# A change to a kernel

A Trainium2 kernel in raw Bass. Each change is traced through the code before it is run; then its result is given, and at the end why.

## The inputs

From the reference program:

~~~python
D_MODEL = 2048
BATCH = 1
SEQ = 256
DEPTH = 2
MEM_LEN = 256
HEAD_DIM = 128
MIX_W = D_MODEL
MEM_HEADS = 4
MEM_W = MEM_HEADS * HEAD_DIM
POOL_W = MIX_W - MEM_W
POOL_WINDOWS = (2, 4, 8, 16)
POOL_GROUPS = len(POOL_WINDOWS)
POOL_GC = POOL_W // POOL_GROUPS
NSA_W = MIX_W - MEM_W
NSA_HEADS = NSA_W // HEAD_DIM
NSA_KV_HEADS = 4
NSA_GROUP = NSA_HEADS // NSA_KV_HEADS
NSA_KV_W = NSA_KV_HEADS * HEAD_DIM
CMP_LEN = 32
CMP_STRIDE = 16
CMP_HID = 256
SEL_LEN = 64
SEL_TOPK = 16
WINDOW = 512
Q_CHUNK = 32
ROT_DIM = HEAD_DIM // 4
ROPE_THETA = 500000.0
NORM_EPS = 1e-6
FORCE_SCORE = 1e4
NEG_INF = -1e30
DEPTH_2 = 1
CHUNK = 64
Q_BLOCK = 128
HEAD_DIM_2 = 64
N_HEADS_DIFF = D_MODEL // (4 * HEAD_DIM_2)
N_HEADS_SB = D_MODEL // (4 * HEAD_DIM_2)
N_HEADS_CH = D_MODEL // (4 * HEAD_DIM_2)
DIFF_WIDTH = N_HEADS_DIFF * 2 * HEAD_DIM_2
SB_WIDTH = N_HEADS_SB * HEAD_DIM_2
CH_WIDTH = N_HEADS_CH * HEAD_DIM_2
MIX_WIDTH = DIFF_WIDTH + SB_WIDTH + CH_WIDTH
LEFT_CHUNKS = 8
def setup_inputs(seed=0):
    out = dict(first_inputs(seed))
    for name, value in second_inputs(seed + 1).items():
        if name != "x":
            out[name + "_2"] = value
    return out
def setup_inputs(seed=0):
    import zlib
    import numpy as np
    out = dict(_drawn_inputs(seed))
    spreads = {}
    factors = {'mem_norm_g': 8.0,
     'kv_norm_g': 5.76,
     'lambda_q2_2': 8.0,
     'lambda_k2_2': 7.136,
     'diff_subln_2': 2.77,
     'sb_norm_2': 2.828,
     'ch_norm_2': 2.772,
     'conv_b_2': 7.008,
     'cmp_pe': 5.885,
     'lambda_q1_2': 64.0,
     'lambda_k1_2': 8.0,
     'ffn_norm_2': 3.381}
    for name, (base, spread) in spreads.items():
        noise = np.random.default_rng([zlib.crc32(name.encode()), seed]).standard_normal(out[name].shape)
        drawn = base * np.exp(spread * noise) if base else spread * noise
        out[name] = jnp.asarray(drawn.astype(out[name].dtype))
    for name, factor in factors.items():
        out[name] = (out[name] * factor).astype(out[name].dtype)
    return out
~~~

## The kernel

This version passes the check below. Parts that the changes do not touch are left out, as marked.

~~~python
from contextlib import ExitStack
import math
import numpy as np
import concourse.bass as bass
from concourse import mybir
F32 = mybir.dt.float32
F32R = mybir.dt.float32r
I32 = mybir.dt.int32
BF16 = mybir.dt.bfloat16
ALU = mybir.AluOpType
ACT = mybir.ActivationFunctionType
AX = mybir.AxisListType
D = 2048
T = 256
KT = 16
UW = 1024
NS = 4
NR = 3
NTOT = 699
WINS = (2, 4, 8, 16)
# ... lines 21 to 23 left out
for _n, _w in (("ng0", 16), ("ng1", 16), ("mg0", 16), ("mg1", 16), ("kvg", 16), ("fing", 16), ("attng", 16),
               ("ffng", 16), ("fin2g", 16), ("pscale", 12), ("cw0", 44), ("cw1", 44), ("cw2", 44), ("cb", 44),
               ("subln", 1), ("sbn", 4), ("chn", 4), ("pe", 64)):
    VEC[_n] = _off
    _off += _w
# ... lines 29 to 35 stand in the diff
NCON = _off
_off = 0
for _n, _w in (("blk", 128), ("tri", 128), ("sbn", 384), ("sbm", 384)):
    CON[_n] = _off
    _off += _w
NCON2 = _off
_off = 0
for _n, _w in (("dd", 384), ("chm", 256)):
    CON[_n] = _off
    _off += _w
NCON3 = _off
def constants():
    c = [np.zeros((128, w), np.float32) for w in (NCON, NCON2, NCON3)]
    def put(n, a):
        which = 1 if n in ("blk", "tri", "sbn", "sbm") else 2 if n in ("dd", "chm") else 0
        c[which][:a.shape[0], CON[n]:CON[n] + a.shape[1]] = a
# ... lines 52 to 57 stand in the diff
    put("cm", diag)
    k = np.arange(256)[None, :]
    q1 = 128 + p
    dd = np.where(k // 64 <= q1 // 64, np.abs(q1 - k), 1e34)
    put("dd", np.concatenate([dd[:, 128:], dd], 1))
    put("chm", np.where(k // 64 <= q1 // 64, 0.0, NEG))
    ok = p < k
    put("sbn", np.where(np.concatenate([ok, ok[:, :128]], 1), 0.0, NEG))
    put("sbm", np.concatenate([ok, ok[:, :128]], 1).astype(np.float32))
# ... lines 67 to 70 left out
    put("ipool", np.tile(np.concatenate([np.float32(1) / np.minimum(np.arange(1, 17), w).astype(np.float32) for w in WINS]), (128, 1)))
# ... lines 72 to 94 left out
    for _ in range(2):
# ... lines 96 to 109 left out
    def wait_ge(self, name, value):
        if self.met.get(name, 0) < value:
            self.e.wait_ge(self.sems[name], value)
            self.met[name] = value
# ... lines 114 to 116 left out
    def start(self, steps):
        self.on.append(steps)
    def tick(self):
        for steps in list(self.on):
# ... lines 121 to 127 left out
def later(n, steps):
    for _ in range(n):
        yield
    yield from steps
class Plan:
    def __init__(self, A):
        self.A = A
        self.units, self.end, self.bank, self.out, self.half, self.zb = [], {}, {}, {}, {}, []
        self.takes = 0
        self.counts = {"out": 0, "out_act": 0}
        self.between = iter(())
    def unit(self, ap, n):
        self.units.append((ap, n))
    def take(self, tile):
        self.bank[tile] = ("g", self.takes % 2)
        self.takes += 1
    def close(self, tile, by="out"):
        self.end[tile] = len(self.units)
# ... lines 146 to 152 left out
    def tile(self, tile, units):
        self.take(tile)
        for i, u in enumerate(units):
            self.unit(*u)
            if i == len(units) - 1:
                self.close(tile)
            self.step()
# ... lines 160 to 170 left out
        for i, (tile, _) in enumerate(tiles):
# ... lines 172 to 184 left out
                self.tile((name, j) if n == len(order) - 1 else (name, "part", m, j), [units(j)[m]])
        for j in range(early, KT):
            self.tile((name, j), units(j))
    def compress(self):
        for w in range(2):
            for _ in range(3):
                yield
            for m in range(8):
                self.unit(self.A["cw1"][8 * w + m], 1024)
                self.zb.append(len(self.units))
# ... lines 195 to 201 stand in the diff
            yield
            if w == 0:
                yield
def plan(A):
    P = Plan(A)
# ... lines 207 to 214 left out
    def pool_group(g):
# ... lines 216 to 220 left out
        P.unit(A["wpool"][g, :, 768:1152], 384)
# ... lines 222 to 225 left out
    for g in range(4):
        if g < 3:
            u_group(g + 1)
# ... lines 229 to 237 stand in the diff
        P.tile(("kw", j), P.halves("wkv", 12 + j))
    P.pair("vs", "wvs")
    P.pair("vw", "wvw")
    for _ in P.between:
# ... lines 242 to 244 left out
    P.tile("gate", [(A["bgate"][0], 576)])
# ... lines 246 to 279 left out
class Memory:
    def __init__(self, nc, ctx):
        def alloc(stack, name, shape, dt=F32):
            return stack.enter_context(nc.sbuf_tensor("s_" + name, shape, dt))
# ... lines 284 to 291 stand in the diff
        self.GFA = fix("gfa", [128, 16])
        self.ACC = [fix(f"acc{i}", [128, T]) for i in range(2)]
        self.PSQ = [fix(f"psq{i}", [128, T]) for i in range(2)]
        self.RB = [fix(f"rb{i}", [128, T]) for i in range(2)]
        self.RC = [fix(f"rc{i}", [128, 2]) for i in range(2)]
        self.NW = fix("nw", [128, T])
        self.CW = fix("cw", [128, 2])
        self.IDB = fix("idb", [128, 128], BF16)
# ... lines 300 to 304 left out
        self.ZT = [fix(f"zt{i}", [128, T]) for i in range(2)]
        self.ET = [fix(f"et{i}", [128, T]) for i in range(2)]
# ... lines 307 to 309 left out
        self.PSS = ctx.enter_context(nc.psum_tensor("pss", [128, 2, 512], F32))
        self.PST = ctx.enter_context(nc.psum_tensor("pst", [128, 2, 512], F32))
        self.PSO = [ctx.enter_context(nc.psum_tensor(f"pso{i}", [128, 512], F32)) for i in range(2)]
# ... lines 313 to 317 left out
        self.COS = alloc(kv, "cos", [32, T])
        self.SIN = alloc(kv, "sin", [32, T])
# ... lines 320 to 336 left out
        l1, l1c, l1p = (ExitStack() for _ in range(3))
# ... lines 338 to 343 left out
        self.KCMP = alloc(l1, "kcmp", [128, 4, 32])
        self.VCMP = alloc(l1, "vcmp", [128, 128])
        self.RT = alloc(l1, "rt0", [32, 2, T])
        self.RTC = alloc(l1, "rtc", [32, 2, 32])
# ... lines 348 to 354 stand in the diff
        self.QM1 = alloc(l1, "qm1", [128, 4, T])
        self.PCT = alloc(l1, "pct", [128, 3, T])
        self.PCS = alloc(l1p, "pcs", [128, 2, 3, 4, 32])
# ... lines 358 to 386 left out
    def con(self, n, w, rows=128):
        return self.C[0:rows, CON[n]:CON[n] + w]
    def con2(self, n, w):
        return self.C2[:, CON[n]:CON[n] + w]
# ... lines 391 to 397 stand in the diff
    return lambda k: (R[:, 0, k, :], R[:, :, k, :], R[:, 1, k, :])
def tensor_program(e, S, P, M):
    w, side, done = Waits(e, S), Side(), [0]
    held = {}
    ident, ones = M.con("ident", 128), M.ONE[:, :]
    def vacant(*banks):
        for b in banks:
            if b in held:
                w.wait_ge(*held[b])
    def unit():
        done[0] += 1
        side.tick()
    def three(o, wh, wl, x, first, last):
        xh, xl = x
        e.matmul(o, wh, xh, start=first, stop=False)
        e.matmul(o, wh, xl, start=False, stop=False)
        return e.matmul(o, wl, xh, start=False, stop=last)
    def ready(name, base=0):
        return lambda k: w.wait_ge(name + "l", base + k + 1)
    def b_unit(o, nk, k0, first, last, x, ready, mw=128):
        c = done[0]
        r = c % NR
        w.wait_ge("wl", c + 1)
        for kk in range(nk):
            ws = slice(kk * mw, kk * mw + mw)
            ready(k0 + kk)
            xh, xx, _ = x(k0 + kk)
            begin, end = first and kk == 0, last and kk == nk - 1
# ... lines 426 to 431 left out
    def tile(t, x, ready, sizes=(8, 8), k0=0, mw=128):
        bank = P.bank[t]
        vacant(bank)
        held[bank] = P.out[t]
        k = k0
        for n, nk in enumerate(sizes):
            b_unit(M.product(bank)[0:mw, :], nk, k, n == 0, n == len(sizes) - 1, x, ready, mw)
            k += nk
            if n == len(sizes) - 1:
                assert done[0] + 1 == P.end[t], t
            unit()
    def group(tiles, x, ready, hook=None):
# ... lines 444 to 452 left out
    def pair(t, x, ready):
# ... lines 454 to 457 left out
        for u in range(8):
            c = done[0]
            r = c % NR
            w.wait_ge("wl", c + 1)
            steps = [(kk, i) for i in range(2) for kk in range(2)] if u == 7 else [(kk, i) for kk in range(2) for i in range(2)]
            for n, (kk, i) in enumerate(steps):
# ... lines 464 to 466 left out
                ts, ws = slice(128 * i, 128 * i + 128), slice(512 * kk, 512 * kk + 512)
# ... lines 468 to 475 left out
    def residual(name, x, ready, order=(0, 1), early=4, sizes=(8, 8)):
# ... lines 477 to 479 left out
                tile((name, j) if n == len(order) - 1 else (name, "part", m, j), x, ready, (sizes[m],), at[m])
# ... lines 481 to 504 left out
    def mem_norm():
        for _ in range(9):
            yield
        w.wait_ge("sqm", KT)
# ... lines 509 to 511 left out
    def lam():
        for _ in range(14):
# ... lines 514 to 516 left out
        e.matmul(M.PSO[0][:, 0:2], ones[0:64, :], M.LAM[:, 4:6], start=True, stop=True).then_inc(S["lam_mm"], 1)
# ... lines 518 to 531 left out
        for _ in range(4):
# ... lines 533 to 544 left out
    def pool_group(g):
        for i in range(3):
            tile(("z", 3 * g + i), H0, ready("h0"))
        for a, nt in ((0, 2), (2, 1)):
            c = done[0]
            r = c % NR
            w.wait_ge("wl", c + 1)
            w.wait_ge("rpl", g + 1)
            for i in range(a, a + nt):
                bank = ("t", 0) if i == 2 else ("o", i)
                o = M.PST[:, 0, 0:T] if i == 2 else M.PSO[i][:, 0:T]
                vacant(bank)
                for k in range(3):
                    ws = slice(((i - a) * 3 + k) * 128, ((i - a) * 3 + k + 1) * 128)
# ... lines 559 to 569 left out
    def compress():
        for v in range(2):
            for _ in range(3):
                yield
            vacant(("t", 0))
            for m in range(8):
                c = done[0]
                r = c % NR
                w.wait_ge("wl", c + 1)
                w.wait_ge("zbl", 8 * v + m + 1)
# ... lines 580 to 601 stand in the diff
            w.wait_ge("htl", v + 1)
            vacant(("o", 0))
            for k in range(2):
                ws = slice(k * 128, k * 128 + 128)
                hh, hl = M.HT[:, 0, k, :], M.HT[:, 1, k, :]
                o = M.PSO[0][:, 0:128]
                if v == 0:
                    x = three(o, M.WH[:, r, ws], M.WL[:, r, ws], (hh, hl), k == 0, k == 1)
                else:
                    e.matmul(o, hh, M.WH[:, r, ws], start=(k == 0), stop=False)
                    e.matmul(o, hh, M.WL[:, r, ws], start=False, stop=False)
                    x = e.matmul(o, hl, M.WH[:, r, ws], start=False, stop=(k == 1))
            x.then_inc(S["units"], 1)
            done[0] += 1
            held["o", 0] = ("cmp", v + 1)
# ... lines 617 to 628 stand in the diff
        vacant(("s", 0), ("s", 1))
        w.wait_ge("rp_c", 11)
        w.wait_ge(*P.out["q", 11])
        for t in range(2):
            for h in range(12):
                o = (t * 12 + h) * 16
                m = e.matmul(M.PSS[:, 0, o:o + 15], M.QN[:, h, t * 128:t * 128 + 128], M.KCMP[:, h // 3, 0:15], start=True, stop=True)
# ... lines 636 to 647 left out
    def nsa_head(h):
        n, g, rr = HEAD["nsa"] + h, h // 3, h % 3
        vacant(("s", 0), ("s", 1))
        w.wait_ge("rp_c", 11)
        for i, K in enumerate((M.KS, M.KW)):
# ... lines 653 to 659 left out
        for _ in range(4):
# ... lines 661 to 686 left out
    def head_norm(n, mat, width, fast=False):
        o = M.PSO[n % 2]
        w.wait_ge("hn_sq", n + 1)
        e.matmul(o[:, T:2 * T], mat, M.ZT[n % 2][:, :], start=True, stop=True).then_inc(S["hn_mm"], 1)
# ... lines 691 to 701 left out
        for _ in range(4):
# ... lines 703 to 739 left out
        for _ in range(6):
# ... lines 741 to 781 left out
        for _ in range(5):
# ... lines 783 to 801 left out
    H, Y = both(M.RH), both(M.RY)
# ... lines 803 to 810 left out
    w.wait_ge("sqx", KT)
# ... lines 812 to 831 left out
    residual("wo0", Y, y0)
    def kv_hook():
        w.wait_ge("sqk", KT)
# ... lines 835 to 843 stand in the diff
    pair("vs", H, ready("kv"))
    pair("vw", H, ready("kv"))
    side.drain()
# ... lines 847 to 853 stand in the diff
            cmp_scores()
        if j == 3:
            cmp_transposes()
    for h in range(12):
        tile(("zq", h), Y, ready("h1"))
        side.start(nsa_head(h))
    for j in range(4):
        tile(("zm", 1, j), Y, ready("h1"))
        side.start(mem_head(1, j))
    residual("wo1", H, y1, early=8)
    def eff_hook():
        w.wait_ge("sqc1", KT)
        w.wait_ge("sqc2", KT)
# ... lines 867 to 887 left out
    def ffn_hook():
        w.wait_ge("sqf", KT)
# ... lines 890 to 903 left out
def scalar_program(e, S, P, M):
    w, side, done = Waits(e, S), Side(), [0]
    def split():
        c = done[0]
        if c >= NTOT:
            return
        done[0] += 1
        n = P.units[c][1]
# ... lines 912 to 918 stand in the diff
            split()
    def tables():
        e.preload_act_table_set("natural_log_exp_and_others")
    def high(R, j, src, gain, name):
        e.activation(R[:, 0, j, :], src, ACT.Copy, scale=gain).then_inc(S[name + "h"], 1)
    def rsqrt(n, dst, src, eps):
        i = NORM[n]
        w.wait_ge("nr_mm", i + 1)
        e.activation(dst, src, ACT.Ln, scale=1.0 / D, bias=M.EPS[:, eps:eps + 1]).then_inc(S["nr_act"], 1)
        w.wait_ge("nr_act", 2 * i + 1)
        e.activation(dst, dst, ACT.Exp, scale=-0.5).then_inc(S["nr_act"], 1)
# ... lines 930 to 933 left out
    def v_tile(t, dst, rc):
        w.wait_ge("units", P.end[t, 1])
        e.activation(dst, M.product(P.bank[t, 1])[:, :], ACT.Copy, scale=M.RC[rc][:, 1:2]).then_inc(S["out_act"], 1)
# ... lines 937 to 941 left out
    def put_y(y, R, j):
        w.wait_ge("y_w", y + 1)
        e.activation(R[:, 0, j, :], M.YT[y % 2][:, :], ACT.Copy).then_inc(S["y_hi"], 1)
    def silu(*t):
        i = ZAT[t]
        yield
        w.wait_ge(*P.out[t])
# ... lines 949 to 955 stand in the diff
        for j in range(8, KT):
            w.wait_ge("l_mem3" if j < 12 else "l_mem4", 16)
# ... lines 958 to 960 left out
    def mem1():
        for j in range(KT):
# ... lines 963 to 965 left out
        for _ in range(9):
# ... lines 967 to 971 left out
    def x_high():
        w.wait_ge("units", P.end[("mv", 0), 1])
# ... lines 974 to 977 left out
    def setup():
        for _ in range(6):
            yield
        w.wait_ge("trig", 1)
        e.activation(M.COS[:, :], M.PR[:, :], ACT.Sin).then_inc(S["sin"], 1)
        for _ in range(6):
            yield
        w.wait_ge("trig", 2)
        e.activation(M.SIN[:, :], M.PR[:, :], ACT.Sin).then_inc(S["sin"], 1)
# ... lines 987 to 990 left out
        e.activation(M.LV[:, 0:2], M.PSO[0][:, 0:2], ACT.Exp).then_inc(S["lam_act"], 1)
    def mem_head(l, j):
# ... lines 993 to 1004 left out
        for _ in range(3):
# ... lines 1006 to 1009 left out
        e.activation(pt[j % 2][:, 0:512], M.PST[:, 0, :], ACT.Copy).then_inc(S["at_pt"], 1)
# ... lines 1011 to 1013 left out
    def rp_split(g):
        w.wait_ge("win", g + 1)
        if g >= 2:
            w.wait_ge("units", P.end["wp", 3 * g - 4])
        e.activation(M.RP[g % 2][:, 0, :, :], M.PP[(1, 0, 1, 0)[g]][:, :, :], ACT.Copy).then_inc(S["rph"], 1)
# ... lines 1019 to 1039 left out
    def compress():
        for v in range(2):
            def zb(m):
                Z = (M.KC, M.VC)[v]
                w.wait_ge("zz", 3)
                w.wait_ge(*P.out[("kc", "vc")[v], 3])
                if m >= 3:
                    w.wait_ge("units", P.zb[8 * v + m - 3])
                elif v:
                    w.wait_ge("units", P.zb[7])
                for i in range(4):
                    l = 4 * m + i
                    x = e.activation(M.zb(m, 0, i), Z[:, :, l:l + 16 * 14 + 1:16], ACT.Identity, bias=M.vec("pe", 32 * v + l))
                x.then_inc(S["zbh"], 1)
            yield
            zb(0)
            yield
            zb(1)
            yield
            for m in range(8):
                if m + 2 < 8:
                    zb(m + 2)
# ... lines 1062 to 1074 stand in the diff
                yield
                yield
    def gates():
        yield
        w.wait_ge("gt_mm", 1)
        e.activation(M.GT[:, :, :].rearrange("p t c -> p (t c)"), M.PSO[1][:, 0:72], ACT.Exp, scale=-1.0).then_inc(S["gt_act"], 1)
# ... lines 1081 to 1086 left out
    def cmp_copies():
# ... lines 1088 to 1090 left out
        e.activation(pf[:, 512:768], M.PST[:, 1, 0:256], ACT.Copy).then_inc(S["pct"], 1)
    def nsa_head(h):
# ... lines 1093 to 1103 left out
        for _ in range(3):
# ... lines 1105 to 1107 left out
        e.activation(M.PT1[h % 2][:, :].rearrange("p (a b) -> p a b", a=2), M.PST[:, :, 0:384], ACT.Copy).then_inc(S["at_pt"], 1)
        for _ in range(3):
# ... lines 1110 to 1117 left out
    def square(n):
        w.wait_ge("l2_o", n + 1)
        w.wait_ge("z_d", 32)
        if n >= 2:
            w.wait_ge("hn_mm", n - 1)
        e.activation(M.ZT[n % 2][:, :], M.PSO[n % 2][:, 0:T], ACT.Square).then_inc(S["hn_sq"], 1)
    def head_rsqrt(n, dim, eps):
# ... lines 1125 to 1128 left out
        e.activation(r, M.PSO[n % 2][:, T:2 * T], ACT.Ln, scale=1.0 / dim, bias=M.EPS[:, eps:eps + 1]).then_inc(S["hn_act"], 1)
        w.wait_ge("hn_act", 2 * n + 1)
        e.activation(r, r, ACT.Exp, scale=-0.5).then_inc(S["hn_act"], 1)
    def ch_pair(p):
# ... lines 1133 to 1140 left out
        for _ in range(3):
# ... lines 1142 to 1145 left out
        e.activation(M.PT2[:, :].rearrange("p (a b) -> p a b", a=2), M.PST[:, :, 0:384], ACT.Copy).then_inc(S["l2_pt"], 1)
# ... lines 1147 to 1154 left out
    def sb_pair(p):
# ... lines 1156 to 1161 left out
        e.activation(sc[:, :, :], M.PSS[:, :, 0:384], ACT.Abs).then_inc(S["sb_act"], 1)
        yield
        w.wait_ge("sb_act", 3 * p + 1)
        e.activation(sc[:, :, :], sc[:, :, :], ACT.Exp, scale=-1.0).then_inc(S["sb_act"], 1)
# ... lines 1166 to 1168 left out
        for _ in range(4):
# ... lines 1170 to 1180 left out
    def diff_head(h):
# ... lines 1182 to 1192 left out
        for _ in range(4):
# ... lines 1194 to 1196 left out
        e.activation(M.PT2[:, 0:384], M.PST[:, 0, 0:384], ACT.Copy).then_inc(S["l2_pt"], 1)
# ... lines 1198 to 1207 left out
    def hidden(j):
# ... lines 1209 to 1213 left out
        e.activation(M.CV[j % 2][:, :], M.GG[j % 2][:, :], ACT.Identity, scale=M.vec("cw2", j), bias=M.vec("cb", j)).then_inc(S["ff_c"], 1)
# ... lines 1215 to 1221 left out
        w.wait_ge("units", P.end["wo2", KT - 1] if hv == 0 else P.end[("wd", 0), KT - 1])
        e.activation(M.HID[:, 0, i, :], M.HH[j % 2][:, :], ACT.Copy).then_inc(S["hidh"], 1)
    def times_g(j):
# ... lines 1225 to 1229 left out
        e.activation(M.X[:, j, :], M.X[:, j, :], ACT.Copy, scale=M.vec("fin2g", j)).then_inc(S["xg"], 1)
# ... lines 1231 to 1270 left out
    def post_kv(j):
        w.wait_ge(*P.out["wo0", j])
        w.wait_ge("units", P.end["z", 11])
        high(M.RH, j, M.X[:, j, :], M.vec("kvg", j), "kv")
    residual("wo0", post_kv)
    nxt(3)
    tables()
    norm_rows("kv", 0, 0)
    side.start(kv_norm())
# ... lines 1280 to 1287 stand in the diff
    v_pair("vw", M.VW[:, 1, :], 1, "kv_c")
    side.drain()
    nxt(24)
# ... lines 1291 to 1306 left out
    def post_c(j):
        w.wait_ge(*P.out["wo1", j])
        w.wait_ge("gfa", 1)
        w.wait_ge("units", P.end["zm", 1, 3])
# ... lines 1311 to 1330 left out
    def post_f(j):
        w.wait_ge(*P.out["wo2", j])
        w.wait_ge("units", P.end["ka", 7])
# ... lines 1334 to 1362 left out
def vector_program(e, S, P, M):
    w, side, done, chained = Waits(e, S), Side(), [0], [0]
    def split():
        c = done[0]
        if c >= NTOT:
            return
# ... lines 1369 to 1375 stand in the diff
            split()
    def chain(ins):
        ins.then_inc(S["dve"], 1)
# ... lines 1379 to 1381 left out
    def low(R, j, src, gain, name):
        w.wait_ge(name + "h", j + 1)
        e.scalar_tensor_tensor(R[:, 1, j, :], src, gain, R[:, 0, j, :].bitcast(F32), ALU.mult, ALU.subtract).then_inc(S[name + "l"], 1)
    def refine(n, r, src, tmp, add):
        i = NORM[n]
        w.wait_ge("nr_act", 2 * i + 2)
        e.scalar_tensor_tensor(tmp, src, add, r, ALU.add, ALU.mult).then_inc(S["nr_dve"], 1)
# ... lines 1389 to 1391 left out
        e.scalar_tensor_tensor(r, tmp, 1.5, r, ALU.add, ALU.mult).then_inc(S["nr_dve"], 1)
# ... lines 1393 to 1398 left out
    def whole(t):
        w.wait_ge("units", P.end[t])
# ... lines 1401 to 1403 left out
    def scaled(t, dst, scale, rb, rows=128):
        chain(summed(t, dst, rows))
        link()
        if scale is None:
            e.tensor_tensor(dst, dst, M.RB[rb][0:rows, :], ALU.mult).then_inc(S["out"], 1)
        else:
            e.scalar_tensor_tensor(dst, dst, scale, M.RB[rb][0:rows, :], ALU.mult, ALU.mult).then_inc(S["out"], 1)
# ... lines 1411 to 1415 left out
    def v_pair(t, dst, rc, n):
# ... lines 1417 to 1419 left out
        e.tensor_scalar(dst, M.product(P.bank[t, 0])[:, :], M.RC[rc][:, 0:1], None, ALU.mult).then_inc(S["out"], 1)
        nxt()
    def put(y):
        if y >= 2:
            w.wait_ge("y_lo", y - 1)
        return M.YT[y % 2][:, :]
    def silu(*t):
# ... lines 1427 to 1434 left out
        e.scalar_tensor_tensor(dst[:, :], M.ET[i % 2][:, :], 1.0, M.ZT[i % 2][:, :], ALU.add, ALU.mult).then_inc(S["z_d"], 1)
    def gate(rb, *t):
        nxt()
        i = ZAT[t]
        if i >= 2:
            w.wait_ge("z_d", i - 1)
# ... lines 1441 to 1454 left out
        for _ in range(9):
# ... lines 1456 to 1490 left out
    def setup():
        w.wait_ge("l_con", 16)
        e.tensor_copy(M.CMB[:, :], M.con("cm", 128))
        e.tensor_copy(M.IDB[:, :], M.con("ident", 128))
# ... lines 1495 to 1503 left out
        e.tensor_scalar(M.SIN[:, :], M.SIN[:, :], M.con("sgn", 1, 32), None, ALU.mult).then_inc(S["sgn"], 1)
# ... lines 1505 to 1511 left out
        e.tensor_tensor(M.LV[:, 3:4], M.LV[:, 2:3], M.LV[:, 0:1], ALU.subtract).then_inc(S["lam"], 1)
    def maxima(n, src, name):
        sv = M.STAT[:, n % 8, :]
        e.tensor_reduce(sv[:, 4:6], src[:, :, 0:128], AX.X, ALU.max, negate=True)
        e.tensor_reduce(sv[:, 6:8], src[:, :, 128:384], AX.X, ALU.max, negate=True).then_inc(S[name], 1)
    def mem_head(l, j):
# ... lines 1518 to 1522 left out
        e.tensor_reduce(sv[:, 4:6], M.PSS[:, j % 2, :].rearrange("p (t w) -> p t w", t=2), AX.X, ALU.max, negate=True).then_inc(S["at_mx"], 1)
# ... lines 1524 to 1527 left out
        for _ in range(3):
            yield
        w.wait_ge("at_o", n + 1)
        w.wait_ge("z_d", ZAT["zm", l, j] + 1)
        y = YAT[f"mem{l}"] + j
        e.tensor_tensor(put(y), M.PSO[j % 2][:, 0:T], (M.ZS0, M.ZS1)[l][j][:, :], ALU.mult).then_inc(S["y_w"], 1)
# ... lines 1534 to 1540 left out
    def pool_y(g, i):
        t = 3 * g + i
        b = M.PST[:, 0, 0:T] if i == 2 else M.PSO[i][:, 0:T]
        w.wait_ge("z_d", ZAT["z", t] + 1)
        e.scalar_tensor_tensor(put(YAT["pool"] + t), b, M.vec("pscale", t), M.ZS0[t % 4][:, :], ALU.mult, ALU.mult).then_inc(S["y_w"], 1)
    def pool_group(g):
# ... lines 1547 to 1550 left out
        w.wait_ge("units", P.end["wp", 3 * g + 1])
# ... lines 1552 to 1554 left out
        w.wait_ge("units", P.end["wp", 3 * g + 2])
        pool_y(g, 2)
        nxt()
    def add(t, j):
# ... lines 1559 to 1561 left out
        e.tensor_tensor(M.X[:, j, :], b[:, 0:T], M.X[:, j, :], ALU.add).then_inc(S["out"], 1)
    def residual(name, post, order=(0, 1), early=4, units=2, begin=None):
        for n, m in enumerate(order):
            for j in range(early):
# ... lines 1566 to 1568 left out
                if n:
                    w.wait_ge(*P.out[name, "part", order[n - 1], j])
# ... lines 1571 to 1584 left out
    def h1_low(a, b):
        for j in range(a, b):
            low(M.RY, j, M.X[:, j, :], M.vec("ng1", j), "h1")
            yield
    def rope(r, x2, cos, sin, n, wd, rt, made):
        rr = rt[:, :, :].rearrange("p a b -> p (a b)")[:, 0:n * wd].rearrange("p (a b) -> p a b", a=n)
        w.wait_ge(*made)
        if r and r != 3:
            w.wait_ge("rp_c", 3 if r == 4 else r)
        e.stream_shuffle(rr, x2, HALVES).then_inc(S["rp_s"], 1)
        yield
        w.wait_ge("rp_s", r + 1)
        e.tensor_tensor(rr, rr, sin.unsqueeze(1).broadcast_to([32, n, wd]), ALU.mult).then_inc(S["rp_a"], 1)
        e.tensor_tensor(x2, x2, cos.unsqueeze(1).broadcast_to([32, n, wd]), ALU.mult).then_inc(S["rp_b"], 1)
        yield
        w.wait_ge("rp_a", r + 1)
        w.wait_ge("rp_b", r + 1)
        e.tensor_tensor(x2, x2, rr, ALU.add).then_inc(S["rp_c"], 1)
    def rope_pair(r, dst, j, made):
        yield
        yield from rope(r, dst[0:32, j - 1:j + 1, :], M.COS[:, :], M.SIN[:, :], 2, T, M.RT, made)
    def compress():
        for v in range(2):
            def zb(m):
                w.wait_ge("zbh", 8 * v + m + 1)
                Z = (M.KC, M.VC)[v]
                for i in range(4):
                    l = 4 * m + i
                    x = e.scalar_tensor_tensor(M.zb(m, 1, i), Z[:, :, l:l + 16 * 14 + 1:16], M.vec("pe", 32 * v + l),
                                               M.zb(m, 0, i).bitcast(F32), ALU.add, ALU.subtract)
                x.then_inc(S["zbl"], 1)
            yield
            zb(0)
            yield
            zb(1)
            yield
            for m in range(8):
                if m + 2 < 8:
# ... lines 1623 to 1639 stand in the diff
            e.tensor_copy(dst, M.PSO[0][:, 0:128]).then_inc(S["cmp"], 1)
            split()
            if v == 0:
                steps = rope(3, M.KCMP[0:32, :, 0:15], M.COS[:, 31:256:16], M.SIN[:, 31:256:16], 4, 15, M.RTC, ("cmp", 1))
                next(steps)
                yield
                next(steps)
                yield
                yield from steps
    def gates():
        yield
        yield
        w.wait_ge("gt_act", 1)
        gf = M.GT[:, :, :].rearrange("p t c -> p (t c)")
        chain(e.tensor_scalar(gf, gf, 1.0, None, ALU.add))
        link()
        e.reciprocal(gf, gf).then_inc(S["gts"], 1)
    def cmp_softmax():
# ... lines 1658 to 1662 left out
        for t in range(2):
            ca = M.con("ca", 32)[:, t * 16:t * 16 + 15].unsqueeze(1).broadcast_to([128, 12, 15])
# ... lines 1665 to 1679 left out
        for t in range(2):
            c01 = M.con("c01", 32)[:, t * 16:t * 16 + 15].unsqueeze(1).broadcast_to([128, 12, 15])
# ... lines 1682 to 1688 left out
    def nsa_head(h):
# ... lines 1690 to 1702 left out
        for _ in range(4):
            yield
        w.wait_ge("at_o", n + 1)
        w.wait_ge("z_d", ZAT["zq", h] + 1)
        e.tensor_tensor(put(YAT["nsa"] + h), M.PSO[h % 2][:, 0:T], M.ZS1[h % 4][:, :], ALU.mult).then_inc(S["y_w"], 1)
    def eff_norms():
# ... lines 1709 to 1714 left out
        w.wait_ge("sqc2", KT)
        for j in range(KT):
            w.wait_ge("hcl", j + 1)
            e.scalar_tensor_tensor(M.X[:, j, :], M.X[:, j, :], M.vec("fing", j), M.RB[0][:, :], ALU.mult, ALU.mult).then_inc(S["x2"], 1)
            yield
    def finish_head(n, gain, const):
# ... lines 1721 to 1725 left out
        e.scalar_tensor_tensor(put(YAT["ch"] + n), M.PSO[n % 2][:, 0:T], gain, r, ALU.mult, ALU.mult).then_inc(S["y_w"], 1)
    def ch_pair(p):
# ... lines 1728 to 1734 left out
        e.tensor_tensor(sc[:, :, 128:384], M.PSS[:, :, 128:384], bt, ALU.add).then_inc(S["ch_bias"], 1)
# ... lines 1736 to 1742 left out
        for _ in range(6):
            yield
        finish_head(p, M.vec("chn", p), 1.0)
    def sb_pair(p):
# ... lines 1747 to 1750 left out
        for _ in range(4):
# ... lines 1752 to 1755 left out
        e.tensor_tensor(s2[:, :, :], z, neg, ALU.add).then_inc(S["sb_neg"], 1)
        w.wait_ge("sb_act", 3 * p + 3)
        e.scalar_tensor_tensor(sc[:, :, :], z, 0.0, sc[:, :, :], ALU.max, ALU.add).then_inc(S["sb_max"], 1)
# ... lines 1759 to 1762 left out
        e.tensor_tensor(s2[:, :, :], s2[:, :, :], M.PST[:, :, 0:384], ALU.subtract).then_inc(S["sb_log"], 1)
        for _ in range(5):
# ... lines 1765 to 1787 left out
        for _ in range(4 if h == 7 else 6):
            yield
        finish_head(8 + h, M.vec("subln", 0), 1.0 - LAM0)
    def hidden(j):
# ... lines 1792 to 1795 left out
        e.scalar_tensor_tensor(cv[:, 1:T], gg[:, 0:T - 1], M.vec("cw1", j), cv[:, 1:T], ALU.mult, ALU.add).then_inc(S["ff_v"], 1)
        w.wait_ge("ff_v", 2 * j + 1)
        e.scalar_tensor_tensor(cv[:, 2:T], gg[:, 0:T - 2], M.vec("cw0", j), cv[:, 2:T], ALU.mult, ALU.add).then_inc(S["ff_v"], 1)
# ... lines 1799 to 1841 left out
    def begin_0(j):
        w.wait_ge("sqx", KT)
# ... lines 1844 to 1847 left out
    nxt()
    normed("kv")
    for j in range(4):
# ... lines 1851 to 1858 stand in the diff
            scaled((n, j), K[:, j, :], None, 0)
            nxt()
            if j % 2:
                side.start(rope_pair((0, 1, 2, 4)[2 * r + j // 2], K, j, P.out[n, j]))
    v_pair("vs", M.VS[:, 0, :], 1, "kv_c")
    side.start(h1_low(8, KT))
    v_pair("vw", M.VW[:, 0, :], 1, "kv_c")
    side.drain()
    for j in range(12):
        nxt()
        scaled(("q", j), M.QN[:, j, :], SCALE, 0)
        nxt()
# ... lines 1871 to 1877 stand in the diff
        nxt()
        scaled(("qm", 1, j), M.QM1[:, j, :], SCALE, 0)
        nxt()
# ... lines 1881 to 1883 left out
    for h in range(12):
        gate(0, "zq", h)
# ... lines 1886 to 1894 left out
    def begin_1(j):
        w.wait_ge("sqk", KT)
# ... lines 1897 to 1919 left out
        for c, (n, scale) in enumerate((("qa", 0.125), ("ka", None))):
# ... lines 1921 to 1938 left out
    for hv in range(2):
# ... lines 1940 to 1962 left out
        def post(j, hv=hv):
            if hv and j == KT - 1:
                w.wait_ge(*P.out[("wd", 1), j])
                w.wait_ge("y_lo", 48)
                e.tensor_tensor(M.YT[0][:, :], M.X[:, j, :], M.X[:, j, :], ALU.mult).then_inc(S["sq15"], 1)
# ... lines 1968 to 1976 left out
def pool_program(e, S, P, M):
    w, side, chained = Waits(e, S), Side(), [0]
    tick = side.tick
    def ticks(n):
        for _ in range(n):
            side.tick()
# ... lines 1983 to 1988 left out
    def square(acc, j, src, name):
# ... lines 1990 to 1997 left out
        e.tensor_tensor(acc, acc, b, ALU.add).then_inc(S[name], 1)
    def normalize(pieces, name):
        for ap, scale in pieces:
            x = e.tensor_scalar(ap, ap, scale, None, ALU.mult)
        x.then_inc(S[name], 1)
    def put_y(y, R, j):
        w.wait_ge("y_hi", y + 1)
        e.tensor_tensor(R[:, 1, j, :], M.YT[y % 2][:, :], R[:, 0, j, :].bitcast(F32), ALU.subtract).then_inc(S["y_lo"], 1)
# ... lines 2006 to 2020 left out
        for _ in range(4):
            yield
        put_y(YAT[f"mem{l}"] + j, (M.RY, M.RH)[l], 12 + j)
    def windows(g):
# ... lines 2025 to 2042 left out
        e.tensor_tensor(dst[:, :, :], dst[:, :, :], ub[:, :, :], ALU.subtract).then_inc(S["win"], 1)
    def rp_split(g):
        w.wait_ge("rph", g + 1)
        w.wait_ge("win", g + 1)
        e.tensor_tensor(M.RP[g % 2][:, 1, :, :], M.PP[(1, 0, 1, 0)[g]][:, :, :], M.RP[g % 2][:, 0, :, :].bitcast(F32), ALU.subtract).then_inc(S["rpl"], 1)
# ... lines 2048 to 2057 left out
        for _ in range(5):
            yield
        put_y(YAT["nsa"] + h, M.RH, h)
    def late():
        for _ in range(5):
# ... lines 2063 to 2065 left out
            x = e.tensor_scalar(M.IDS[:, h, :], M.con("ident", 128), -float(2.0 ** (-(h + 1))), None, ALU.mult)
# ... lines 2067 to 2074 left out
        e.tensor_tensor(M.BT[:, :, :], M.BT[:, :, :], chm, ALU.add).then_inc(S["bt"], 1)
# ... lines 2076 to 2081 left out
        for _ in range(7):
# ... lines 2083 to 2086 left out
        for _ in range(4):
# ... lines 2088 to 2092 left out
        for _ in range(8):
# ... lines 2094 to 2102 left out
        for _ in range(5 if h == 7 else 8):
            yield
        put_y(YAT["diff"] + h, M.RH, h)
    def hidden(j):
        i = j % 22
        for _ in range(5):
            yield
        w.wait_ge("hidh", j + 1)
        e.tensor_tensor(M.HID[:, 1, i, :], M.HH[j % 2][:, :], M.HID[:, 0, i, :].bitcast(F32), ALU.subtract).then_inc(S["hidl"], 1)
# ... lines 2112 to 2152 left out
    def post_kv(j):
        w.wait_ge(*P.out["wo0", j])
# ... lines 2155 to 2164 stand in the diff
    tick()
    ticks(4)
    w.wait_ge("cmp", 2)
    e.memset(M.PCS[:, :, :, :, :], 0.0).then_inc(S["pz"], 1)
    ticks(4)
    for h in range(12):
        ticks(2)
# ... lines 2172 to 2175 left out
    def post_c(j):
# ... lines 2177 to 2190 left out
        e.tensor_tensor(M.ACC[1][:, :], M.ACC[1][:, :], b2, ALU.add).then_inc(S["sqc2"], 1)
# ... lines 2192 to 2233 left out
def sync_program(e, S, P, M, A, out):
    w, issued = Waits(e, S), [0]
    def weights():
        c = issued[0]
        if c >= NTOT:
            return
        issued[0] += 1
        ap, n = P.units[c]
        if c >= NS:
            w.wait_ge("wl", c - NS + 1)
        e.dma_start(M.ST[:, c % NS, 0:n], ap).then_inc(S[f"st{c % NS}"], 16)
# ... lines 2245 to 2257 left out
    for g in range(4):
        e.dma_start(M.X[:, 4 * g:4 * g + 4, :], A["x"][:, 4 * g:4 * g + 4, :]).then_inc(S[f"l_x{g}"], 16)
        weights()
        weights()
    e.dma_start(M.C[:, :], A["con"]).then_inc(S["l_con"], 16)
# ... lines 2263 to 2272 left out
    for n, (name, v, a, b) in enumerate((("fin_dve", 1, 0, 1), ("fin_pool", 1, 11, 12), ("fin_dve", 2, 1, 3), ("fin_pool", 2, 12, 14),
                                         ("fin_dve", 3, 3, 6), ("fin_pool", 3, 14, 16), ("fin_dve", 4, 6, 9), ("fin_dve", 5, 9, 11))):
        w.wait_ge(name, v)
        e.dma_start(out[:, a:b, :], M.X[:, a:b, :]).then_inc(S["stored"], 16)
# ... lines 2277 to 2279 left out
        P = plan(A)
        assert len(P.units) == NTOT, len(P.units)
        S = Sems(nc, ctx)
        M = Memory(nc, ctx)
# ... lines 2284 to 2299 left out
def b_pack(w, kt):
    K, F = w.shape
    a = w.reshape(K // (128 * kt), kt, 128, F // 128, 128).transpose(3, 0, 2, 1, 4)
    return np.ascontiguousarray(a).reshape(-1, 128, kt * 128)
def a_pack(w, kt):
    K, F = w.shape
# ... lines 2306 to 2367 left out
~~~

## The check

Each version is built for the chip and then run in the instruction-level simulator with its race detector on. The run must end, and the outputs must be finite and agree with the reference within bounds. A version can fail by a data race, a semaphore race, a deadlock, NaN or inf, wrong values, a read of memory that it has not written, or a refusal by the build. The simulator fills memory that was never written with NaN and refuses most reads of bytes that still belong to an earlier tile.

## Change 1, to the kernel above

~~~diff
--- before.py
+++ after.py
@@ -29,7 +29,7 @@
 NVEC = _off
 CON = {}
 _off = 0
-for _n, _w in (("ident", 128), ("cm", 128), ("ca", 32), ("c01", 32), ("ipool", 64),
+for _n, _w in (("ident", 128), ("stk", 64), ("gstk", 36), ("cm", 128), ("ca", 32), ("c01", 32), ("ipool", 64),
                ("inv", 1), ("sgn", 1)):
     CON[_n] = _off
     _off += _w
@@ -52,6 +52,8 @@
     p = np.arange(128)[:, None]
     f = np.arange(128)[None, :]
     put("ident", (p == f).astype(np.float32))
+    put("stk", (p % 64 == f[:, 0:64]).astype(np.float32))
+    put("gstk", ((p < 72) & (p % 36 == f[:, 0:36])).astype(np.float32))
     put("blk", (p // 64 == f // 64).astype(np.float32))
     put("tri", (p >= f).astype(np.float32))
     diag = np.where(f <= p, 0.0, NEG)
@@ -195,7 +197,7 @@
                 if m == 7:
                     self.close(("cw1", w), None)
                 yield
-            for _ in range(4):
+            for _ in range(6):
                 yield
             self.unit(self.A["cw2"][w], 256)
             self.close(("cw2", w), None)
@@ -229,9 +231,9 @@
         pool_group(g)
     P.residual("wo0", lambda j: P.halves("wo0", j), (0, 1), 4)
     P.group([(("kc", j), P.halves("wkv", j)) for j in range(4)])
+    P.between = P.compress()
     for j in range(4):
         P.tile(("vc", j), P.halves("wkv", 4 + j))
-    P.between = P.compress()
     for j in range(4):
         P.tile(("ks", j), P.halves("wkv", 8 + j))
     for j in range(4):
@@ -284,8 +286,8 @@
         def fix(name, shape, dt=F32):
             return alloc(ctx, name, shape, dt)
         self.ST = fix("stage", [128, NS, UW])
-        self.WH = fix("wh", [128, NR, UW], F32R)
-        self.WL = fix("wl", [128, NR, UW], F32R)
+        self.W = fix("w", [128, NR, 2, UW], F32R)
+        self.WH, self.WL = self.W[:, :, 0, :], self.W[:, :, 1, :]
         self.X = fix("x", [128, KT, T])
         self.C = fix("cons", [128, NCON])
         self.V = fix("vec", [128, NVEC])
@@ -348,7 +350,7 @@
         self.GT = alloc(l1, "gt", [128, 2, 36])
         self.KC = alloc(l1c, "kc", [128, 4, T])
         self.VC = alloc(l1c, "vc", [128, 4, T])
-        self.ZB = [alloc(l1c, f"zb{i}", [128, 2, 4, 128], F32R) for i in range(3)]
+        self.ZB = [alloc(l1c, f"zb{i}", [128, 4, 128], F32R) for i in range(3)]
         self.HT = alloc(l1c, "ht", [128, 2, 2, 128], F32R)
         l1c.close()
         self.QN = alloc(l1, "qn", [128, 12, T])
@@ -391,7 +393,18 @@
     def vec(self, n, j):
         return self.V[:, VEC[n] + j:VEC[n] + j + 1]
     def zb(self, m, part, i):
-        return self.ZB[m % 3][:, part, i, :].rearrange("p (h n) -> p h n", h=4)[:, :, 0:15]
+        return self.ZB[m % 3][:, i, 64 * part:64 * part + 64].rearrange("p (h n) -> p h n", h=4)[:, :, 0:15]
+    def gate_weights(self, r):
+        return self.W[:, r, :, :].rearrange("p s c -> p (s c)")[:, 0:KT * 72].rearrange("p (k c) -> p k c", k=KT)
+    def weights(self, c, part, n):
+        if n == KT * 36:
+            return self.gate_weights(c % NR)[:, :, 36 * part:36 * part + 36]
+        return self.W[:, c % NR, part, 0:n]
+    def staged(self, c, n):
+        s = self.ST[:, c % NS, 0:n]
+        return s.rearrange("p (k c) -> p k c", k=KT) if n == KT * 36 else s
+    def hid(self, part):
+        return self.HT[:, part, :, :].rearrange("p a (h n) -> p a h n", h=4)[:, :, :, 0:16]
     def product(self, bank):
         return self.PSG[bank[1]] if bank[0] == "g" else self.PST[:, bank[1], :]
 def both(R):
@@ -580,22 +593,20 @@
                 zb = M.ZB[m % 3]
                 for i in range(4):
                     ws = slice(i * 256, i * 256 + 256)
-                    o = M.PST[:, 0, 0:T]
-                    e.matmul(o, zb[:, 0, i, :], M.WH[:, r, ws], start=(m == 0 and i == 0), stop=False)
-                    e.matmul(o, zb[:, 0, i, :], M.WL[:, r, ws], start=False, stop=False)
-                    x = e.matmul(o, zb[:, 1, i, :], M.WH[:, r, ws], start=False, stop=(m == 7 and i == 3))
+                    x = e.matmul(M.PST[:, 0, :], zb[:, i, :], M.W[:, r, :, ws], start=(m == 0 and i == 0), stop=(m == 7 and i == 3))
                 x.then_inc(S["units"], 1)
                 done[0] += 1
                 yield
-            held["t", 0] = ("hcs", v + 1)
-            for _ in range(3):
+            held["t", 0] = ("hsum", v + 1)
+            yield
+            vacant(("s", 0))
+            w.wait_ge("hsum", v + 1)
+            for k in range(2):
+                x = e.matmul(M.PSS[:, 0, 64 * k:64 * k + 64], M.ZT[v][:, 128 * k:128 * k + 128], M.con("stk", 64), start=True, stop=True)
+            x.then_inc(S["hct"], 1)
+            held["s", 0] = ("hcs", v + 1)
+            for _ in range(5):
                 yield
-            vacant(("s", 0))
-            w.wait_ge("hcs", v + 1)
-            e.transpose(M.PSS[:, 0, 0:128], M.ZT[v][:, 0:128], ident)
-            e.transpose(M.PSS[:, 0, 128:256], M.ZT[v][:, 128:256], ident).then_inc(S["hct"], 1)
-            held["s", 0] = ("htl", v + 1)
-            yield
             c = done[0]
             r = c % NR
             w.wait_ge("wl", c + 1)
@@ -617,12 +628,24 @@
             if v == 0:
                 yield
                 yield
+    def gate_tile():
+        bank = P.bank["gate"]
+        vacant(bank)
+        held[bank] = P.out["gate"]
+        c = done[0]
+        r = c % NR
+        w.wait_ge("wl", c + 1)
+        for k in range(KT):
+            ready("h1")(k)
+            m = e.matmul(M.product(bank)[0:72, :], M.gate_weights(r)[:, k, :], Y(k)[1], start=(k == 0), stop=(k == KT - 1))
+        m.then_inc(S["units"], 1)
+        unit()
     def gates():
         yield
         vacant(("o", 1))
         w.wait_ge(*P.out["gate"])
         for t in range(2):
-            m = e.transpose(M.PSO[1][:, 36 * t:36 * t + 36], M.ZT[0][0:36, t * 128:t * 128 + 128], ident[0:36, 0:36])
+            m = e.matmul(M.PSO[1][:, 36 * t:36 * t + 36], M.ZT[0][0:72, t * 128:t * 128 + 128], M.con("gstk", 36, 72), start=True, stop=True)
         m.then_inc(S["gt_mm"], 1)
         held["o", 1] = ("gt_act", 1)
     def cmp_scores():
@@ -835,9 +858,9 @@
         norm_rows("kv", [(ones, M.ACC[0][:, :])])
         side.start(kv_cols())
     group([("kc", j) for j in range(4)], H, ready("kv"), kv_hook)
+    side.start(compress())
     for j in range(4):
         tile(("vc", j), H, ready("kv"))
-    side.start(compress())
     for n in ("ks", "kw"):
         for j in range(4):
             tile((n, j), H, ready("kv"))
@@ -847,7 +870,7 @@
     for j in range(12):
         tile(("q", j), Y, ready("h1"))
     side.start(gates())
-    tile("gate", Y, ready("h1"), (16,), 0, 36)
+    gate_tile()
     for j in range(4):
         tile(("qm", 1, j), Y, ready("h1"))
         if j == 1:
@@ -912,7 +935,7 @@
         w.wait_ge(f"st{c % NS}", 16 * (c // NS + 1))
         if c >= NR:
             w.wait_ge("units", c - NR + 1)
-        e.activation(M.WH[:, c % NR, 0:n], M.ST[:, c % NS, 0:n], ACT.Copy).then_inc(S["wh"], 1)
+        e.activation(M.weights(c, 0, n), M.staged(c, n), ACT.Copy).then_inc(S["wh"], 1)
     def nxt(n=1):
         for _ in range(n):
             side.tick()
@@ -949,7 +972,7 @@
         if i >= 2:
             w.wait_ge("z_d", i - 1)
         if i >= 16:
-            w.wait_ge("hcs", 2)
+            w.wait_ge("htl", 2)
         e.activation(M.ET[i % 2][:, :], M.ZT[i % 2][:, :], ACT.Tanh).then_inc(S["z_t"], 1)
     def mem_rest():
         yield
@@ -1062,13 +1085,18 @@
                 split()
                 yield
             yield
-            w.wait_ge("units", P.end["cw1", v])
+            yield
+            w.wait_ge("hct", v + 1)
             w.wait_ge("z_d", 16)
-            e.activation(M.ET[v][:, :], M.PST[:, 0, 0:T], ACT.Tanh, scale=0.5).then_inc(S["hct_a"], 1)
-            yield
-            yield
-            w.wait_ge("hct", v + 1)
-            e.activation(M.HT[:, 0, :, :], M.PSS[:, 0, 0:T].rearrange("p (a b) -> p a b", a=2), ACT.Copy).then_inc(S["hth"], 1)
+            e.activation(M.ET[v][:, 0:128], M.PSS[:, 0, 0:128], ACT.Tanh, scale=0.5).then_inc(S["hct_a"], 1)
+            yield
+            yield
+            w.wait_ge("hcs", v + 1)
+            w.wait_ge("zz", 4)
+            if v:
+                w.wait_ge("units", P.end["cw2", 0])
+            e.activation(M.hid(0), M.ET[v][:, 128:256].rearrange("p (a h n) -> p a h n", a=2, h=4), ACT.Copy).then_inc(S["hth"], 1)
+            yield
             yield
             split()
             if v == 0:
@@ -1280,8 +1308,8 @@
     nxt(5)
     w.wait_ge("units", P.end["wo0", KT - 1])
     side.start(h1_high(0, 8))
+    side.start(compress())
     nxt(8)
-    side.start(compress())
     nxt(16)
     v_pair("vs", M.VS[:, 1, :], 1, "kv_c")
     side.start(h1_high(8, KT))
@@ -1369,7 +1397,7 @@
         done[0] += 1
         n = P.units[c][1]
         w.wait_ge("wh", c + 1)
-        e.tensor_tensor(M.WL[:, c % NR, 0:n], M.ST[:, c % NS, 0:n], M.WH[:, c % NR, 0:n], ALU.subtract).then_inc(S["wl"], 1)
+        e.tensor_tensor(M.weights(c, 1, n), M.staged(c, n), M.weights(c, 0, n), ALU.subtract).then_inc(S["wl"], 1)
     def nxt(n=1):
         for _ in range(n):
             side.tick()
@@ -1623,17 +1651,21 @@
                     zb(m + 2)
                 split()
                 yield
+            w.wait_ge("units", P.end["cw1", v])
+            w.wait_ge("z_d", 16)
+            e.tensor_reduce(M.ZT[v][:, :], M.PST[:, 0, :].rearrange("p (s t) -> p t s", s=2), AX.X, ALU.add).then_inc(S["hsum"], 1)
+            yield
             yield
             yield
             w.wait_ge("hct_a", v + 1)
-            he, bank = M.ET[v][:, :], M.PST[:, 0, 0:T]
+            he, hs = M.ET[v][:, 0:128], M.ET[v][:, 128:256]
             chain(e.tensor_scalar(he, he, 1.0, 0.5, ALU.add, ALU.mult))
             link()
-            e.tensor_tensor(M.ZT[v][:, :], bank, he, ALU.mult).then_inc(S["hcs"], 1)
+            e.tensor_tensor(hs, M.PSS[:, 0, 0:128], he, ALU.mult).then_inc(S["hcs"], 1)
+            yield
             yield
             w.wait_ge("hth", v + 1)
-            e.tensor_tensor(M.HT[:, 1, :, :], M.PSS[:, 0, 0:T].rearrange("p (a b) -> p a b", a=2), M.HT[:, 0, :, :].bitcast(F32),
-                            ALU.subtract).then_inc(S["htl"], 1)
+            e.tensor_tensor(M.hid(1), hs.rearrange("p (a h n) -> p a h n", a=2, h=4), M.hid(0).bitcast(F32), ALU.subtract).then_inc(S["htl"], 1)
             yield
             w.wait_ge("units", P.end["cw2", v])
             dst = M.KCMP[:, :, :].rearrange("p h n -> p (h n)") if v == 0 else M.VCMP[:, :]
@@ -1851,8 +1883,8 @@
         scaled(("kc", j), M.KC[:, j, :], None, 0)
         nxt()
     side.start(h1_low(0, 8))
+    side.start(compress())
     tiles("vc", 4, M.VC, None, 0)
-    side.start(compress())
     for r, (n, K) in enumerate((("ks", M.KS), ("kw", M.KW))):
         for j in range(4):
             nxt()
@@ -1871,7 +1903,7 @@
         if j % 2:
             side.start(rope_pair(5 + j // 2, M.QN, j, P.out["q", j]))
     w.wait_ge("hct", 2)
-    scaled("gate", M.ZT[0][0:36, :], None, 0, 36)
+    scaled("gate", M.ZT[0][0:72, :], None, 0, 72)
     side.start(gates())
     nxt()
     for j in range(4):
@@ -2155,10 +2187,11 @@
         square(M.ACC[0][:, :], j, M.X[:, j, :], "sqk")
     residual(post_kv)
     ticks(8)
-    ticks(8)
     w.wait_ge("units", P.end["wo0", KT - 1])
     for i in range(3):
-        e.memset(M.ZB[i][:, :, :, :].bitcast(F32), 0.0).then_inc(S["zz"], 1)
+        e.memset(M.ZB[i][:, :, :].bitcast(F32), 0.0).then_inc(S["zz"], 1)
+    e.memset(M.HT[:, :, :, :].bitcast(F32), 0.0).then_inc(S["zz"], 1)
+    ticks(8)
     ticks(32)
     side.drain()
     ticks(24)
~~~

### Trace

1. The hunks, in order.
- Constants: `stk` (64 columns) and `gstk` (36) join `M.C`, with their `put` lines.
- `Plan.compress`: 6 yields instead of 4 before the `cw2` unit. `P.between` starts before the `vc` tiles.
- Memory: `WH`/`WL` become views of `W [128, NR, 2, UW]`; each `ZB[i]` shrinks to `[128, 4, 128]`. New helpers are `zb`, `gate_weights`, `weights`, `staged` and `hid`.
- TensorE: the `cw1` product fills all of PST bank 0; a `stk` matmul goes into PSS bank 0. `gate_tile` and a `gstk` matmul into PSO[1] are new, and compress starts earlier.
- ScalarE: split views, the Tanh source, `hid(0)`, the `htl` wait in `silu`, an earlier start.
- VectorE: split views, `hsum`, `hs` in ET, `hid(1)`, an earlier start, a 72-row gate.
- Pool: HT is zeroed (`zz` reaches 4), and eight ticks move behind the memsets.

2. Constants. `p % 64 == f[:, 0:64]` has shape (128, 64). `(p < 72) & (p % 36 == f[:, 0:36])` has shape (128, 36). The widths match the table. They cost 400 bytes per partition while the ZB tiles lose 6 KiB. The full total cannot be formed.

3. Layout of `cw1`. `zb(m, part, i)` addresses columns `64*part + 16*h + n`, n < 15. One matmul has 128 stationary columns and a moving operand `M.W[:, r, :, ws]` of 2 x 256 = 512 columns, exactly one bank of output. Rows 0-63 hold high z times (WH | WL), rows 64-127 low z times the same. The start flag falls only at m=0, i=0, so all 32 matmuls accumulate in one group. Column n=15 of each head is never written by `zb`, but the Pool memsets cover it and `zb` waits `zz` 3.

4. Folding. `tensor_reduce(M.ZT[v], PST.rearrange("p (s t) -> p t s", s=2))` gives WH+WL per row. The matmul with `ZT[v][:, 128k:128k+128]` stationary and `stk` moving gives out[hidden, n] = ZT[n] + ZT[64+n], already transposed, in PSS columns 64k to 64k+63. Both operands are fp32. The second matmul's start flag clears bits, not data, as the Trainium skill's PSUM page states, and nothing accumulates after it. The low-by-low term is extra accuracy.

5. Activation. Tanh at scale 0.5, then (t+1)*0.5, then times PSS is silu of the sum, as before. `hid(part)` takes 16 of each head's 32 columns; ET[v][:, 128:256] unfolds to 2 x 4 x 16, the same shape. Are columns 16-31 of HT ever unwritten? The new memset zeroes all of HT, and `hid(0)` waits `zz` 4. VectorE writes `hid(1)` after `hth`, so it is ordered behind that memset too. The patterns have three free dimensions, of which a (step 128) and h (step 32) are mergeable.

6. Reuse of HT at v=1. ScalarE waits `units` at `P.end["cw2", 0]`; VectorE follows through `hth`. TensorE's v=0 reads are therefore finished.

7. PSUM owners. PST bank 0 has one reader, the reduce; TensorE itself waits `hsum`, and `held["t", 0]` names it. PSS bank 0 is read by Tanh (`hct_a`), then by VectorE after `wait_ge("hct_a", v + 1)`, so the two readers cannot collide. `held["s", 0] = ("hcs", v + 1)` covers both, since `hcs` follows `hct_a`. `hid(0)` no longer reads PSUM.

8. ZT and ET. The reduce waits `z_d` 16. ZT[v] is then read only by the `stk` matmuls, finished at `hct`; VectorE waits `hct` 2 before the gate overwrites ZT[0], and later ZT writes come behind it. ET[v] is read until `htl`; `silu` now waits `htl` 2 before the next Tanh overwrites it. The changed wait covers this longer life.

9. Unit order. Counting ticks from the first `vc` unit, TensorE does `cw1` m=0 at tick 4 and m=7 at tick 11, leaves at 12, does the `stk` matmul at 13, yields through 17, and does `cw2` at 18. The plan puts m=7 at 11, six yields at 12-17, and `cw2` at 18. For v=1: m=0 at 23, m=7 at 30, `cw2` at 37 on both sides. `vc`, `ks`, `kw`, `vs` and `vw` supply 8 units each, 40 ticks, so the generator ends inside `vw`.

10. Could the engines wait in a cycle? For v=0: VectorE `hsum` at tick 12 needs TensorE 11; TensorE 13 needs `hsum`; ScalarE Tanh at 14 needs `hct`; VectorE 15 needs `hct_a`; ScalarE 16 needs `hcs`; VectorE 17 needs `hth`; TensorE 18 needs `htl`. Every dependence goes to an earlier tick. ScalarE makes its extra split at tick 18. VectorE at 18 waits for `cw2` before its own extra split: it has done 17 main and 8 side splits plus its lead, and TensorE needs 18+9, so the lead must be two. The old code had the same arithmetic at tick 16. The initial lead lies in omitted lines, but this hunk does not lessen it.

11. The earlier start. `zb(0)` on ScalarE at tick 2 waits `P.out["kc", 3]`; VectorE issues that before starting compress. For v=1 `zb(0)` comes at tick 21, while `vc` 3 is written around tick 8. `zz` 3 comes from Pool after `units` at the end of `wo0`, which needs nothing from compress.

12. Aliasing. With KC at offset 0: KC 0-4 KiB, VC 4-8, ZB 8-14, HT 14-16. QN takes 0-12 and QM1 12-16. VectorE writes QN and QM1 after `side.drain()`, hence after both `cmp` copies, which wait for `cw2`. PCS is cleared after `cmp` 2. HT's new place was inside the old ZB, which was cleared behind the same `wo0` wait.

13. Gate. Unit size 576 = 16 x 36 selects `gate_weights`: 1152 contiguous columns of slot r, crossing from the WH half into the WL half. Is the WL half still being read by unit c-3? ScalarE waits `units` c-2 before writing, which proves that unit finished and covers both halves. VectorE writes columns 36-71 after `wh`. The 72-column stationary against `Y(k)[1]` (2 x 256) fills `[0:72, 512]`; `scaled` sums halves over 72 rows, and `gstk` adds row c to row 36+c. Another unit of 576 columns would be packed wrongly; the printed sizes are 1024, 768 (from the 768 start), 384 and 256.

14. Names. `hsum` is a new semaphore; whether `Sems` makes names on demand stands in omitted lines, and the verdict does not rest on it. The `WH` and `WL` views keep their indexing `[:, r, ws]`.

15. Weighing. No fault was found. The riskiest new access is the ET[v] upper half, live until `hid(1)`, closed by `w.wait_ge("htl", 2)` in `silu`. Next is the cross-half gate write, closed by `w.wait_ge("units", c - NR + 1)`. What remains is space, an operand-rank rule, or an omitted line. The forecast is that the version passes.

Verdict before the run: it passes the check (chance of passing: 85 in 100).

### Result

The version deadlocked.

~~~text
DeadlockException: Deadlock detected!
simulate(): machine quiescent with 61 timeline(s) still parked — deadlock:
  core 0 I-13449: parked on SemWait { wait: SyncWait { sync_type: semaphore, id: 103, ant_name: Some("q_units"), wait_mode: sem_ge_imm, wait_value: Some(175), wait_reg: None }, receive_overhead_ns: 8 }
  core 0 I-16940: parked on SemWait { wait: SyncWait { sync_type: semaphore, id: 223, ant_name: Some("q_rp_s"), wait_mode: sem_ge_imm, wait_value: Some(4), wait_reg: None }, receive_overhead_ns: 7 }
[cut]
~~~

## Trying a fix

`q_rp_s` 4 belongs to I-16940 and `q_units` 175 to I-13449; the rest is cut. In VectorE's `compress`, `rope(3, ...)` waits `rp_s` 4, three shuffles before it plus its own. Counted from the first `vc` tick, the `ks` ropes shuffle at ticks 14 and 18 and the `kw` ropes at 22 and 26. Compress started after `vc` shuffled at 24, fourth. The moved `side.start(compress())` brings it to tick 18, ahead of the second `ks` rope in the side list. At tick 19 only three shuffles exist, and the fourth stands behind the wait on VectorE itself. The `units` wait is likely a consequence. A repair must number ropes in the new order: compress 1, then 2, 3, 4. Rope 2 must wait `rp_c` 1, because compress finishes only at tick 20. Renumbering keeps the total of 11 and the early start.

~~~diff
--- before.py
+++ after.py
@@ -1618,6 +1618,6 @@
         rr = rt[:, :, :].rearrange("p a b -> p (a b)")[:, 0:n * wd].rearrange("p (a b) -> p a b", a=n)
         w.wait_ge(*made)
-        if r and r != 3:
-            w.wait_ge("rp_c", 3 if r == 4 else r)
+        if r and r != 1:
+            w.wait_ge("rp_c", 1 if r == 2 else r)
         e.stream_shuffle(rr, x2, HALVES).then_inc(S["rp_s"], 1)
         yield
@@ -1673,5 +1673,5 @@
             split()
             if v == 0:
-                steps = rope(3, M.KCMP[0:32, :, 0:15], M.COS[:, 31:256:16], M.SIN[:, 31:256:16], 4, 15, M.RTC, ("cmp", 1))
+                steps = rope(1, M.KCMP[0:32, :, 0:15], M.COS[:, 31:256:16], M.SIN[:, 31:256:16], 4, 15, M.RTC, ("cmp", 1))
                 next(steps)
                 yield
@@ -1892,5 +1892,5 @@
             nxt()
             if j % 2:
-                side.start(rope_pair((0, 1, 2, 4)[2 * r + j // 2], K, j, P.out[n, j]))
+                side.start(rope_pair((0, 2, 3, 4)[2 * r + j // 2], K, j, P.out[n, j]))
     v_pair("vs", M.VS[:, 0, :], 1, "kv_c")
     side.start(h1_low(8, KT))
~~~

Every `rp_s`, `rp_a` and `rp_b` wait now counts operations already issued. RT stays guarded: rope 2 waits for rope 0 through `rp_c` 1, rope 3 waits `rp_c` 3 and rope 4 waits `rp_c` 4, while compress uses RTC. The order at tick 18 rests on two ticks per `vc` tile, in left-out lines. The deadlock may also have hidden a later fault in the gate or the hidden layer. Space is unchanged. A pass is more likely than not. Chance of passing: 79 in 100.

The patched version passed the check.

The pass confirms that ranks fitted to the new issue order end the deadlock; it was not run on a chip. That compress shuffles ahead of the second `ks` rope at tick 18 rests on tick counts in left-out lines, as the forecast says. The patch cures the fault and keeps the early start. The try says that a repair must number the ropes anew, which is too strict: any repair will do that leaves no rope waiting for an increment that VectorE issues later and still has each rope wait for its own shuffle and multiplies and for the earlier use of RT, such as semaphores of its own for the rope in compress, with the other ranks and the waits for 11 adjusted. Only the renumbering was run. Its three hunks were run only together, so none is proven alone.

## Why change 1 failed

The rule comes from the code and the message: an in-order stream cannot pass a wait whose increment it issues later. `rope` uses its literal `r` as a rank in the issue order. Before the change that rank was right, because compress started after `vc` and came behind the first `kw` rope. A chip would hang too; the Trainium skill's "Debugging Trainium Hangs" lists unsatisfiable waits as a cause.

The trace in hindsight. Step 10 went wrong. It declared "Every dependence goes to an earlier tick" after following only the `hsum` to `htl` chain, and then added only the `cw2` split. It stopped VectorE at tick 18, where the next lines are the `cmp` copy and `steps = rope(3, ...)`. No step visited `rope` or `rope_pair((0, 1, 2, 4)[2 * r + j // 2], ...)`, so the fixed ranks were assumed to survive the move.

The printed code gave the shift. The start moves eight ticks earlier, and compress grows by two ticks before its rope, so that rope comes six ticks earlier against unchanged `kw` tiles. Step 15's "No fault was found" fell with step 10.

The positions in step 9 (4, 11, 18, 23, 30, 37) stand. VectorE's tick 18 in step 10 also stands, and set beside the printed rope starts it was enough to find the fault. A slip without effect is in step 1: `zb` is not a new helper, since the diff only changes its return line.

To carry over. When a side generator's start is moved or its number of yields changes, list every semaphore that it shares with other code on its engine, and check that literal ranks such as `r + 1` still match the new issue order, through to the generator's last instruction.
